# A change to a kernel

A Trainium2 kernel in Tile for eight cores. Each change is traced through the code before it is run; then its result is given, and at the end why.

## The inputs

From the reference program:

~~~python
D_MODEL = 2048
BATCH = 1
SEQ = 512
DEPTH = 1
GRID_W = 64
CTX_LEN = 256
CHUNK = 128
ROWS_PER_CHUNK = CHUNK // GRID_W
MIX_W = D_MODEL
A_WIDTH = MIX_W // 2
A_HEADS = 8
A_HEAD_DIM = A_WIDTH // A_HEADS
B_WIDTH = MIX_W - A_WIDTH
B_HEADS = 4
B_DV = B_WIDTH // B_HEADS
B_DK = B_DV // 2
B_KEY_W = B_HEADS * B_DK
GATE_RANK = 16
GATE_TAU = 16.0
FFN_HIDDEN = -(-8 * D_MODEL // (3 * 256)) * 256
P_IN = 2 * A_WIDTH + 2 * B_KEY_W + 2 * B_WIDTH + 2 * GATE_RANK
EPS = 1e-6
kernel_name = 'hybrid_gmlp_gla_prefix_dit'
_drawn_inputs = setup_float32
def setup_float32(seed: int = 0) -> dict:
    key = jax.random.key(0)
    ks = iter(jax.random.split(key, 32))
    f32 = jnp.float32
    def nrm(shape, scale=1.0):
        return jax.random.normal(next(ks), shape, f32) * scale
    def gain(shape):
        return 1.0 + nrm(shape, 0.05)
    L = DEPTH
    return {
        'x': nrm((BATCH, SEQ, D_MODEL)),
        'c': nrm((BATCH, D_MODEL)),
        'ctx': nrm((BATCH, CTX_LEN, D_MODEL)),
        'c_ctx': nrm((D_MODEL,)),
        'w_mod': nrm((L, D_MODEL, 6 * D_MODEL), 0.5 * D_MODEL ** -0.5),
        'b_mod': nrm((L, 6 * D_MODEL), 0.01),
        'g_pre_mix': gain((L, D_MODEL)),
        'g_post_mix': gain((L, D_MODEL)),
        'g_pre_ffn': gain((L, D_MODEL)),
        'g_post_ffn': gain((L, D_MODEL)),
        'w_in': nrm((L, D_MODEL, P_IN), D_MODEL ** -0.5),
        'gmlp_ln_g': gain((L, A_WIDTH)),
        'gmlp_ln_b': nrm((L, A_WIDTH), 0.01),
        'gmlp_ws': nrm((L, A_HEADS, CHUNK, CHUNK), CHUNK ** -0.5),
        'gmlp_bs': gain((L, A_HEADS, CHUNK)),
        'gla_wd2_fwd': nrm((L, GATE_RANK, B_KEY_W), GATE_RANK ** -0.5),
        'gla_bd_fwd': nrm((L, B_KEY_W), 0.1),
        'gla_wd2_bwd': nrm((L, GATE_RANK, B_KEY_W), GATE_RANK ** -0.5),
        'gla_bd_bwd': nrm((L, B_KEY_W), 0.1),
        'gla_out_g': gain((L, B_WIDTH)),
        'w_out': nrm((L, MIX_W, D_MODEL), MIX_W ** -0.5),
        'w_ffn_in': nrm((L, D_MODEL, 2 * FFN_HIDDEN), D_MODEL ** -0.5),
        'w_ffn_out': nrm((L, FFN_HIDDEN, D_MODEL), FFN_HIDDEN ** -0.5),
    }
def setup_float32(seed=0):
    import zlib
    import numpy as np
    out = dict(_drawn_inputs(seed))
    spreads = {}
    factors = {'ctx': 2.773,
     'c_ctx': 4.233,
     'b_mod': 3.519,
     'g_post_mix': 3.499,
     'g_pre_ffn': 2.853,
     'g_post_ffn': 3.79,
     'gmlp_ln_g': 6.208,
     'gmlp_ln_b': 64.0,
     'gmlp_bs': 6.447,
     'gla_wd2_fwd': 3.473,
     'gla_bd_fwd': 8.0,
     'gla_wd2_bwd': 2.837,
     'gla_bd_bwd': 8.0,
     'gla_out_g': 6.951}
    for name, (base, spread) in spreads.items():
        noise = np.random.default_rng([zlib.crc32(name.encode()), seed]).standard_normal(out[name].shape)
        drawn = base * np.exp(spread * noise) if base else spread * noise
        out[name] = __import__('jax').numpy.asarray(drawn.astype(out[name].dtype))
    for name, factor in factors.items():
        out[name] = (out[name] * factor).astype(out[name].dtype)
    return out
def setup_inputs():
    return {k: jnp.asarray(v).astype(jnp.bfloat16) for k, v in setup_float32(0).items()}
~~~

## The kernel

This version passes the check below. Parts that the changes do not touch are left out, as marked.

~~~python
import contextlib
import numpy as np
import concourse.bass as bass
from concourse import mybir
BF = mybir.dt.bfloat16
F32 = mybir.dt.float32
AF = mybir.ActivationFunctionType
OP = mybir.AluOpType
ORDERED = {mybir.EngineType.Activation, mybir.EngineType.SP, mybir.EngineType.Pool, mybir.EngineType.PE}
RG = [list(range(8))]
D = 2048
KT = 16
EPS = 1e-6
CLAMP = 38.0
HID = 704
DBG = {}
def input_shard_spec():
    return {"w_ffn_out": (None, None, ("core_a", "core_b", "hbm"))}
def _decay_tables():
    t = np.arange(128)
    tabs = np.zeros((128, 2, 640), np.float32)
    for d in range(2):
        def span(lo, hi):
            return ((t >= lo) & (t < hi)).astype(np.float32)
        for i in range(128):
# ... lines 26 to 46 left out
    ident = np.eye(128, dtype=np.float32)
# ... lines 48 to 51 left out
    tot = np.full((128, 1), 1.0 / 16.0, np.float32)
# ... lines 53 to 59 left out
C_ID, C_REP, C_TAB = 0, 128, 256
C_TOT = C_TAB + 1280
C_MF = C_TOT + 2
C_W = C_MF + 256
class Mem:
    def __init__(self, pool):
        self.pool, self.n = pool, 0
    def at(self, off, shape, dt, name):
        return self.pool.tile(list(shape), dt, name=name, tag=name, offset=off)
def kernel(tc, ins, outs):
# ... lines 70 to 79 left out
    pid = nc.sync.partition_id()
    dma = nc.sync.dma_start
    with tc.sbuf_pool(name="small", bufs=1) as sm, tc.sbuf_pool(name="big", bufs=1) as bigp, \
            tc.psum_pool(name="psum", bufs=8) as pp, contextlib.ExitStack() as order:
        order.enter_context(tc.manual_schedule(engines=ORDERED))
        def ps(shape, dt=F32):
            return pp.tile(list(shape), dt, name="ps", tag="ps")
        def t(shape, dt, name, bufs=None):
            if bufs:
                return sm.tile(list(shape), dt, name=name, tag=name, bufs=bufs)
            return sm.tile(list(shape), dt, name=name, tag=name)
        big = Mem(bigp)
        mm = nc.tensor.matmul
# ... lines 93 to 99 left out
        wm2 = big.at(R4, [128, 3, KT, 256], BF, "wm2")
# ... lines 101 to 114 left out
        ident = cst[:, C_ID:C_ID + 128]
        tabs = cst[:, C_TAB:C_TAB + 1280].rearrange("p (d m) -> p d m", d=2)
        wmod = ins["w_mod"]
# ... lines 118 to 120 left out
        W_D, W_K, W_VV, W_V, W_Q = 0, 32, 160, 288, 416
        def ldw(dst0, n, src, parts=1):
            kn = KT // parts
            for p in range(parts):
                dma(out=win[:, kn * p:kn * p + kn, dst0:dst0 + n], in_=wi[0, 128 * kn * p:128 * kn * (p + 1), src].rearrange("(k p) c -> p k c", p=128))
        def ldm(kh, m):
            dma(out=wm1[kh][m][:], in_=wmod[0, 1024 * kh:1024 * kh + 1024, bass.ds(pid * 256 + 2048 * m, 256)].rearrange("(k p) c -> p k c", p=128))
# ... lines 128 to 132 left out
        dma(out=xown[0:64, :], in_=xd[0, bass.ds(pid * 64, 64), :])
        dma(out=xown[64:96, :], in_=cd[0, bass.ds(pid * 32, 32), :])
        ldm(0, 0)
        ldm(0, 1)
        dma(out=rowb[0:2, :], in_=bmod[0, 0:4096].rearrange("(m c) -> m c", c=2048)[:, bass.ds(pid * 256, 256)])
        dma(out=rowb[2:3, :], in_=ins["g_pre_mix"][:, bass.ds(pid * 256, 256)])
        ldm(1, 0)
        ldm(1, 1)
        def ldk(q, n):
            dma(out=win[:, 4 * q:4 * q + 4 * n, W_K:W_K + 128], in_=wi[0, 512 * q:512 * q + 512 * n, bass.ds((pid // 2) * 128 + 2560, 128)].rearrange("(k p) c -> p k c", p=128))
# ... lines 143 to 147 left out
        lbrow = t([1, 128], BF, "lbrow")
        bs = t([1, 128], BF, "bs")
        psel = t([32, 4, 128], BF, "psel")
        rowb2 = t([9, 256], BF, "rowb2")
        xres = t([128, 4, 256], BF, "xres")
# ... lines 153 to 155 left out
        ssall = t([32, 128], BF, "ssall")
        eps_t = t([128, 1], F32, "eps_t")
# ... lines 158 to 162 left out
        ones = ones_t[:]
# ... lines 164 to 166 left out
        def rsqrt(dst, src, n=1):
            nc.gpsimd.tensor_tensor(out=dst, in0=src, in1=half_t[0:src.shape[0], 0:n], op=OP.pow)
# ... lines 169 to 172 left out
        lnexp = lambda: nc.scalar.preload_act_table_set("natural_log_exp_and_others")
# ... lines 174 to 205 left out
        def modulate(k):
            R, h = k // 2, k % 2
            src = xg[k // 4][:, :, k % 4, :]
            for (c0, c1_, w, s0, s1) in ((0, 256, 1, 64, 96), (256, 768, 0, 0, 64)):
                dst = xT[:, k, c0:c1_].rearrange("p (r c) -> p r c", r=8)
                sc, sh = modT[:, R, 4 * h + w:4 * h + w + 1], modT[:, R, 4 * h + 2 + w:4 * h + 3 + w]
                if w == 0 or k % 4 == 3:
                    nc.vector.tensor_scalar(out=dst, in0=src[:, :, s0:s1], scalar1=sc, scalar2=sh, op0=OP.mult, op1=OP.add)
                else:
                    nc.scalar.activation(dst, src[:, :, s0:s1], AF.Identity, scale=sc, bias=sh)
        def send_x(q):
            inc = cc.remote_dma_broadcast_einops(xg[q][:].rearrange("p r k c -> p r (k c)"), xsb[q][:].rearrange("p k c -> p (k c)"), remote_sem=s_x[q], repeat="R p f -> S p R f")
            cc.wait_inc(s_x[q], inc, acquire=[xg[q][:]])
# ... lines 219 to 243 left out
        send_x(2)
        nc.gpsimd.memset(win[0:1, 8, W_K:W_K + 1], 0.0)
        ldk(2, 1)
        modulate(1)
        modulate(2)
        nc.scalar.copy(xsb[3][:], xch[3][:])
        send_x(3)
        nc.gpsimd.memset(win[0:1, 12, W_K:W_K + 1], 0.0)
        ldk(3, 1)
        dma(out=wd2s[0:16, 0:128], in_=ins["gla_wd2_fwd"][0, :, bass.ds((pid // 2) * 128, 128)])
        dma(out=wd2s[16:32, 128:256], in_=ins["gla_wd2_bwd"][0, :, bass.ds((pid // 2) * 128, 128)])
        dma(out=bd[:, 0:128], in_=ins["gla_bd_fwd"][:, bass.ds((pid // 2) * 128, 128)])
        dma(out=bd[:, 128:256], in_=ins["gla_bd_bwd"][:, bass.ds((pid // 2) * 128, 128)])
        ldw(W_Q, 128, bass.ds((pid // 2) * 128 + 2048, 128))
        dma(out=cst[:, 256:C_W], in_=ctab[:, 256:C_W])
        ldw(W_VV, 128, bass.ds(pid * 128 + 3072, 128))
        dma(out=ws[:], in_=ins["gmlp_ws"][0, bass.ds(pid, 1), :, :].rearrange("o i j -> (o i) j"))
        dma(out=lbrow[:], in_=ins["gmlp_ln_b"][:, bass.ds(pid * 128, 128)])
        dma(out=bs[:], in_=ins["gmlp_bs"][0, bass.ds(pid, 1), :])
        dma(out=psel[:], in_=pstab[bass.ds(pid, 1), :, :, :].rearrange("o a n b -> (o a) n b"))
        ldw(W_V, 128, bass.ds(pid * 128 + 1024, 128))
        dma(out=rowb2[0:4, :], in_=bmod[0, 4096:12288].rearrange("(m c) -> m c", c=2048)[:, bass.ds(pid * 256, 256)])
        for m, nm in enumerate(("g_post_mix", "g_pre_ffn", "g_post_ffn")):
            dma(out=rowb2[4 + m:5 + m, :], in_=ins[nm][:, bass.ds(pid * 256, 256)])
        dma(out=rowb2[7:8, 0:128], in_=ins["gla_out_g"][:, bass.ds(pid * 128, 128)])
        dma(out=rowb2[8:9, 0:128], in_=ins["gmlp_ln_g"][:, bass.ds(pid * 128, 128)])
        dma(out=wug[:, :, 0:128], in_=wi[0, :, bass.ds(pid * 128, 128)].rearrange("(k p) c -> p k c", p=128))
        dma(out=wug[:, :, 128:256], in_=wi[0, :, bass.ds(pid * 128 + 4096, 128)].rearrange("(k p) c -> p k c", p=128))
        dma(out=xres[:], in_=xd[0, :, bass.ds(pid * 256, 256)].rearrange("(t p) c -> p t c", p=128))
        for m in range(3):
            dma(out=wm2[:, m, :, :], in_=wmod[0, :, bass.ds(pid * 256 + 2048 * (m + 2), 256)].rearrange("(k p) c -> p k c", p=128))
        dma(out=wout[:], in_=ins["w_out"][0, :, bass.ds(pid * 256, 256)].rearrange("(k p) c -> p k c", p=128))
        GOFF = R5
        for k in range(3, KT):
            modulate(k)
        E1 = [big.at(GOFF + 4096 * d, [128, 4, 4, 128], BF, "E1%d" % d) for d in range(2)]
        EDq = [big.at(GOFF + 8192 + 1024 * d, [128, 4, 128], BF, "EDq%d" % d) for d in range(2)]
# ... lines 281 to 283 left out
        kI = [big.at(GOFF + 16384 + 1536 * d, [128, 6, 128], BF, "kI%d" % d) for d in range(2)]
        kIN = [big.at(GOFF + 19456 + 1536 * d, [128, 6, 128], BF, "kIN%d" % d) for d in range(2)]
        scS = [big.at(GOFF + 22528 + 1024 * d, [128, 4, 128], BF, "scS%d" % d) for d in range(2)]
        Sf = [[big.at(GOFF + 28672 + 2048 * d + 512 * n, [128, 128], F32, "Sf%d%d" % (d, n)) for n in range(4)] for d in range(2)]
        Sb = [big.at(GOFF + 25600 + 1024 * d, [128, 4, 128], BF, "Sb%d" % d) for d in range(2)]
        Sc = [big.at(GOFF + 24576 + 512 * d, [128, 128], F32, "Sc%d" % d) for d in range(2)]
        EC = big.at(GOFF + 27648, [128, 2, 2, 128], BF, "EC")
        Dc = [big.at(GOFF + 28672 + 2048 * d, [128, 4, 128], F32, "Dc%d" % d) for d in range(2)]
        la = big.at(GOFF + 32768, [128, 6, 256], BF, "la")
        kT = big.at(GOFF + 35840, [128, 768], BF, "kT")
        vv = big.at(GOFF + 37376, [128, 6, 128], BF, "vv")
        qT = big.at(GOFF + 38912, [128, 512], BF, "qT")
        def proj(w0, c0, c1_):
            p = ps([128, c1_ - c0])
            for k in range(KT):
                mm(p[:], lhsT=win[:, k, w0:w0 + 128], rhs=xT[:, k, c0:c1_], start=(k == 0), stop=(k == KT - 1))
            return p
        pwm = ps([128, 256])
        def warm(n):
            for i in range(n):
                mm(pwm[:], lhsT=ident, rhs=cst[:, 0:256], start=True, stop=True)
        warm(9)
        pdx, pdc, pkx_, pkc_ = ps([128, 512]), ps([128, 256]), ps([128, 512]), ps([128, 256])
        def dproj(kk):
            for (pd, c0, c1_) in ((pdx, 256, 768), (pdc, 0, 256)):
                for g4 in range(4):
                    k = 4 * kk + g4
                    mm(pd[32 * g4:32 * g4 + 32, :], lhsT=win[:, k, W_D:W_D + 32], rhs=xT[:, k, c0:c1_], start=(kk == 0), stop=(kk == 3), tile_position=(0, 32 * g4))
        def kproj(ka, kb):
            for (pd, c0, c1_) in ((pkc_, 0, 256), (pkx_, 256, 768)):
                for k in range(ka, kb):
                    mm(pd[:], lhsT=win[:, k, W_K:W_K + 128], rhs=xT[:, k, c0:c1_], start=(k == 0), stop=(k == KT - 1))
# ... lines 316 to 342 left out
        def la_exp(pr):
            nc.scalar.activation(azs[pr][:], azs[pr][:], AF.Exp, scale=-1.0)
        def la_ln(pr):
            nc.scalar.activation(azs[pr][:], azs[pr][:], AF.Ln, bias=1.0)
            nc.vector.scalar_tensor_tensor(out=la[:, 2 * pr:2 * pr + 2, :], in0=pls[pr][:], scalar=0.0, in1=azs[pr][:], op0=OP.min, op1=OP.subtract)
# ... lines 348 to 356 left out
        nc.vector.tensor_scalar(out=qT[:], in0=pk[:], scalar1=128.0 ** -0.5, scalar2=None, op0=OP.mult)
        pv = ps([128, 2, 128])
        for n in range(2):
            for k in range(KT):
                mm(pv[:, n, :], lhsT=xT[:, k, 128 * n:128 * n + 128], rhs=win[:, k, W_VV:W_VV + 128], start=(k == 0), stop=(k == KT - 1))
        nc.vector.tensor_copy(vv[:, 0:2, :], pv[:])
        tot = t([128, 2, 6], F32, "tot")
        kTv = kT[:].rearrange("p (n i) -> p n i", n=6)
        kx = kTv[:, 2:6, :]
        qx = qT[:].rearrange("p (n i) -> p n i", n=4)
        vg = t([128, 4, 128], F32, "vg")
        def mul(o, a, b):
            nc.vector.tensor_tensor(out=o, in0=a, in1=b, op=OP.mult)
        def e1(d, n):
            pe = ps([128, 512])
            mm(pe[:], lhsT=la[:, 2 + n, 128 * d:128 * d + 128], rhs=tabs[:, d, 0:512], start=True, stop=True)
            nc.scalar.activation(E1[d][:, n, :, :].rearrange("p g i -> p (g i)"), pe[:], AF.Exp)
        def ed(d):
            pdd = ps([128, 4, 128])
            for n in range(4):
                mm(pdd[:, n, :], lhsT=la[:, 2 + n, 128 * d:128 * d + 128], rhs=tabs[:, d, 512:640], start=True, stop=True)
            nc.vector.tensor_scalar(out=Dc[d][:], in0=pdd[:], scalar1=CLAMP, scalar2=-CLAMP, op0=OP.min, op1=OP.max)
            nc.scalar.activation(EDq[d][:], Dc[d][:], AF.Exp)
            nc.scalar.activation(EDk[d][:], Dc[d][:], AF.Exp, scale=-1.0)
        def vtile(n):
            pv = ps([128, 256])
            c0 = 256 + 128 * n
            for k in range(KT):
                mm(pv[:], lhsT=xT[:, k, c0:c0 + 128], rhs=win[:, k, W_VV:W_VV + 256], start=(k == 0), stop=(k == KT - 1))
            nc.vector.tensor_copy(vv[:, 2 + n, :], pv[:, 0:128])
            nc.scalar.activation(vg[:, n, :], pv[:, 128:256], AF.Gelu_apprx_tanh)
        def muls(d):
            ql, kl = (64, 0) if d == 0 else (0, 64)
            mul(kI[d][:, 2:6, :], kx, E1[d][:, :, 3, :])
            mul(qI[d][:], qx, E1[d][:, :, 2, :])
            mul(qA[d][:], qx[:, :, ql:ql + 64], E1[d][:, :, 0, ql:ql + 64])
            mul(kA[d][:, :, kl:kl + 64], kx[:, :, kl:kl + 64], E1[d][:, :, 0, kl:kl + 64])
            for b in range(2):
                q0 = 64 * b + (32 if d == 0 else 0)
                k0 = 64 * b + (0 if d == 0 else 32)
                mul(qB[d][:, :, b, :], qx[:, :, q0:q0 + 32], E1[d][:, :, 1, q0:q0 + 32])
                mul(kB[d][:, :, b, k0:k0 + 32], kx[:, :, k0:k0 + 32], E1[d][:, :, 1, k0:k0 + 32])
            mul(qD[d][:], qx, EDq[d][:])
            for b in range(4):
                mul(kD[d][:, :, b, 32 * b:32 * b + 32], kx[:, :, 32 * b:32 * b + 32], EDk[d][:, :, 32 * b:32 * b + 32])
        pt_ = ps([128, 2, 6])
        for d in range(2):
            for n in range(6):
                mm(pt_[:, d, n:n + 1], lhsT=la[:, n, 128 * d:128 * d + 128], rhs=cst[:, C_TOT:C_TOT + 1], start=True, stop=True)
        nc.scalar.activation(tot[:], pt_[:], AF.Exp)
        pc = ps([128, 2, 2, 128])
        for d in range(2):
            for n in range(2):
                mm(pc[:, d, n, :], lhsT=la[:, n, 128 * d:128 * d + 128], rhs=tabs[:, d, 384:512], start=True, stop=True)
        nc.scalar.activation(EC[:], pc[:], AF.Exp)
        for d in range(2):
            mul(kI[d][:, 0:2, :], kTv[:, 0:2, :], EC[:, d, :, :])
        for n in range(4):
            e1(0, n)
        ed(0)
        for n in range(4):
            e1(1, n)
        muls(0)
        vtile(0)
        ed(1)
        vtile(1)
        muls(1)
        prb2 = ps([128, 2, 16], BF)
        nc.tensor.transpose(prb2[:, 0, 0:9], rowb2[:, 0:128], ident[0:9, 0:9])
        nc.tensor.transpose(prb2[:, 1, 0:7], rowb2[0:7, 128:256], ident[0:7, 0:7])
        colb2 = t([128, 9, 2], F32, "colb2")
        nc.vector.tensor_copy(colb2[:, 0:7, :].rearrange("p m h -> p h m"), prb2[:, :, 0:7])
        nc.vector.tensor_copy(colb2[:, 7:9, 0], prb2[:, 0, 7:9])
        def trans(d):
            ptr = ps([128, 8, 128], BF)
            need = [0, 1] + ([2, 3, 4] if d == 0 else [3, 4, 5])
            for n in need:
                nc.tensor.transpose(ptr[:, n, :], kI[d][:, n, :], ident)
            lo, hi = need[2], need[4] + 1
            nc.scalar.copy(kIN[d][:, 0:2, :], ptr[:, 0:2, :])
            nc.scalar.copy(kIN[d][:, lo:hi, :], ptr[:, lo:hi, :])
        def states():
            corder = [[0, 1], [1, 0]]
            xorder = [[0, 1, 2, 3], [3, 2, 1, 0]]
            pkc, pkx = [], []
            for d in range(2):
                pkc.append(ps([128, 2, 128]))
                for n in range(2):
                    mm(pkc[d][:, n, :], lhsT=kIN[d][:, n, :], rhs=vv[:, n, :], start=True, stop=True)
                pkx.append(ps([128, 4, 128]))
                for n in xorder[d][0:3]:
                    mm(pkx[d][:, n, :], lhsT=kIN[d][:, 2 + n, :], rhs=vv[:, 2 + n, :], start=True, stop=True)
                nc.scalar.copy(Sc[d][:], pkc[d][:, corder[d][0], :])
            for d in range(2):
                nc.vector.scalar_tensor_tensor(out=Sf[d][xorder[d][0]][:], in0=Sc[d][:], scalar=tot[:, d, corder[d][1]:corder[d][1] + 1], in1=pkc[d][:, corder[d][1], :], op0=OP.mult, op1=OP.add)
            for ii in range(4):
                for d in range(2):
                    n = xorder[d][ii]
                    nc.gpsimd.tensor_copy(Sb[d][:, n, :], Sf[d][n][:])
                    if ii < 3:
                        nc.vector.scalar_tensor_tensor(out=Sf[d][xorder[d][ii + 1]][:], in0=Sf[d][n][:], scalar=tot[:, d, 2 + n:3 + n], in1=pkx[d][:, n, :], op0=OP.mult, op1=OP.add)
        def scores(d):
            psc = ps([128, 4, 128])
            for n in range(4):
                for b in range(4):
                    mm(psc[:, n, 32 * b:32 * b + 32], lhsT=kD[d][:, n, b, :], rhs=qD[d][:, n, 32 * b:32 * b + 32], start=(n == 0 and b == 0), stop=False)
                for b in range(2):
                    q0 = 64 * b + (32 if d == 0 else 0)
                    mm(psc[:, n, q0:q0 + 32], lhsT=kB[d][:, n, b, :], rhs=qB[d][:, n, b, :], start=False, stop=False)
                ql = 64 if d == 0 else 0
                mm(psc[:, n, ql:ql + 64], lhsT=kA[d][:, n, :], rhs=qA[d][:, n, :], start=False, stop=(n == 3))
            msk = cst[:, C_MF + 128 * d:C_MF + 128 * d + 128].unsqueeze(1).to_broadcast([128, 4, 128])
            nc.vector.tensor_tensor(out=scS[d][:], in0=psc[:], in1=msk, op=OP.mult)
        uT = t([128, 4, 128], BF, "uT")
        gh = t([128, 4, 128], BF, "gh")
        G = t([128, 4, 128], F32, "G")
        def ug(n):
            c0 = 256 + 128 * n
            def proj_t(j):
                p = ps([128, 128])
                for k in range(KT):
                    mm(p[:], lhsT=wug[:, k, 128 * j:128 * j + 128], rhs=xT[:, k, c0:c0 + 128], start=(k == 0), stop=(k == KT - 1))
                return p
            p = proj_t(0)
            nc.scalar.activation(uT[:, n, :], p[:], AF.Gelu_apprx_tanh)
            yield
            p = proj_t(1)
            if n == 0:
                e = t([128, 128], F32, "ge")
                nc.scalar.activation(e[:], p[:], AF.Exp, scale=-1.0)
                nc.scalar.activation(e[:], e[:], AF.Ln, bias=1.0)
                nc.scalar.activation(e[:], e[:], AF.Exp, scale=-1.0)
                nc.vector.scalar_tensor_tensor(out=G[:, n, :], in0=e[:], scalar=2.0, in1=p[:], op0=OP.mult, op1=OP.mult)
                yield
                return
            nc.scalar.activation(gh[:, n, :], p[:], AF.Tanh, scale=0.5)
            nc.vector.scalar_tensor_tensor(out=G[:, n, :], in0=gh[:, n, :], scalar=1.0, in1=p[:], op0=OP.add, op1=OP.mult)
            yield
        def steps(g, n=100):
            for _ in range(n):
                if next(g, "end") == "end":
                    return
        order.close()
        order.enter_context(tc.manual_schedule(engines=ORDERED | {mybir.EngineType.DVE}))
        st = t([128, 4, 6], F32, "st")
        def bn(n):
            nc.vector.bn_stats(st[:, n, :], vg[:, n, :])
        vtile(2)
        bn(0)
        bn(1)
        trans(0)
        trans(1)
        vtile(3)
        bn(2)
        wf = ins["w_ffn_in"]
        wfih = [big.at(r, [128, 8, 2 * HID], BF, "wfi%d" % i) for i, r in enumerate((R1, R2))]
        def ldwfi(h, q, part):
            ks = 1024 * h + 512 * q
            for (o, n, so) in (((0, 352, 0),), ((768, 352, 8 * HID),),
                               ((352, 352, 352),), ((1120, 288, 8 * HID + 352), (704, 64, 8 * HID + 640)))[part]:
                dma(out=wfih[h][:, 4 * q:4 * q + 4, o:o + n], in_=wf[0, ks:ks + 512, bass.ds(pid * HID + so, n)].rearrange("(k p) c -> p k c", p=128))
        def gated_ldwfi(*pieces):
            h, q, part = pieces[0]
            o = (0, 768, 352, 1120)[part]
            nc.gpsimd.memset(wfih[h][0:1, 4 * q:4 * q + 4, o:o + 1], 0.0)
            for p in pieces:
                ldwfi(*p)
        for p in ((0, 0, 0), (0, 0, 1)):
            ldwfi(*p)
        pw = ps([128, 128], BF)
        nc.tensor.transpose(pw[:], ws[:], ident)
        wsT = t([128, 128], BF, "wsT")
        wsum = t([1, 128], BF, "wsum")
        nc.vector.tensor_copy(wsT[:], pw[:])
        states()
        pws = ps([1, 128])
        mm(pws[:], lhsT=ones[:, 0:1], rhs=wsT[:], start=True, stop=True)
        nc.scalar.copy(wsum[:], pws[:])
        scores(0)
        scores(1)
        bn(3)
        pb = ps([128, 128])
        mm(pb[:], lhsT=lbrow[:], rhs=wsum[:], start=True, stop=False)
        mm(pb[:], lhsT=ones[0:1, :], rhs=bs[:], start=False, stop=True)
        bsb = t([128, 128], F32, "bsb")
        nc.scalar.copy(bsb[:], pb[:])
        sums = t([128, 4, 4], F32, "sums")
        sg = t([128, 4, 9, 4], F32, "sg")
        nc.vector.memset(sg[:, :, 8, :], 0.0)
        nc.vector.memset(sg[:, :, 8, 0:4:3], EPS)
        for tt in range(4):
            nc.scalar.activation(t([128, 256], BF, "nj", bufs=2)[:], xres[:, tt, :], AF.Square, scale=D ** -0.5, accum_out=sums[:, tt, 3:4])
        mv = t([128, 4, 2], F32, "mv")
        for n in range(4):
            nc.vector.bn_aggr(mv[:, n, :], st[:, n, :])
        outgh = t([128, 1], F32, "outgh")
        nc.vector.tensor_scalar(out=outgh[:], in0=colb2[:, 7, 0:1], scalar1=0.5, scalar2=None, op0=OP.mult)
        vr = t([128, 4], F32, "vr")
        nc.vector.tensor_scalar(out=vr[:], in0=mv[:, :, 1], scalar1=EPS, scalar2=None, op0=OP.add)
        vr2 = t([128, 4], F32, "vr2")
        rsqrt(vr2[:], vr[:], 4)
        u0 = ug(0)
        next(u0)
        lnexp()
        pos = [ps([128, 2, 128]) for i in range(2)]
        sq = big.at(GOFF, [128, 512], BF, "sq")
        pss = ps([4, 128])
        for m in (1, 0):
            for n in (2 * m + 1, 2 * m):
                pon = pos[m][:, n % 2, :]
                for d in range(2):
                    mm(pon, lhsT=vv[:, 2 + n, :], rhs=scS[d][:, n, :], start=(d == 0), stop=False)
                for d in range(2):
                    mm(pon, lhsT=Sb[d][:, n, :], rhs=qI[d][:, n, :], start=False, stop=(d == 1))
            nc.scalar.activation(sq[:, 256 * m:256 * m + 256], pos[m][:].rearrange("p n i -> p (n i)"), AF.Square)
        pmc = ps([128, 8])
        def mod2(m, wt):
            for h in range(2):
                for k in range(KT):
                    mm(pmc[:, 2 * m + h:2 * m + h + 1], lhsT=wt[:, k, 128 * h:128 * h + 128], rhs=cs[:, 0, k:k + 1], start=(k == 0), stop=(k == KT - 1))
        steps(u0)
        for n in (3, 2, 1, 0):
            mm(pss[:], lhsT=sel4[:, 3 - n:7 - n], rhs=sq[:, 128 * n:128 * n + 128], start=(n == 3), stop=(n == 0))
        ssm = big.at(GOFF + 6144, [4, 128], BF, "ssm")
        nc.vector.tensor_copy(ssm[:], pss[:])
        inc = cc.remote_dma_broadcast_einops(ssall[:], ssm[:], remote_sem=s_ss, repeat="R p f -> S (R p) f")
        cc.wait_inc(s_ss, inc, acquire=[ssall[:]])
        gated_ldwfi((0, 1, 0), (0, 1, 1))
        mod2(0, wm2[:, 0, :, :])
        vn = t([128, 4, 128], BF, "vn")
        for n in range(4):
            nc.vector.tensor_scalar(out=vn[:, n, :], in0=vg[:, n, :], scalar1=mv[:, n, 0:1], scalar2=vr2[:, n:n + 1], op0=OP.subtract, op1=OP.mult)
        mcol = t([128, 8], F32, "mcol")
        P1c, S2c, A2c, P3c = [mcol[:, 2 * m:2 * m + 2] for m in range(4)]
        P1, P3 = mpar[:, 0, :], mpar[:, 1, :]
        dg = [t([128, 2, 128], BF, "dg%d" % i) for i in range(2)]
        def row_diag(col):
            for h in range(2):
                nc.vector.tensor_scalar(out=dg[0][:, h, :], in0=ident, scalar1=col[:, h:h + 1], scalar2=None, op0=OP.mult)
                nc.vector.scalar_tensor_tensor(out=dg[1][:, h, :], in0=ident, scalar=col[:, h:h + 1], in1=dg[0][:, h, :], op0=OP.mult, op1=OP.subtract)
        def row_bcast(dst):
            pb_ = ps([128, 2, 128])
            for h in range(2):
                for i in range(2):
                    mm(pb_[:, h, :], lhsT=ones, rhs=dg[i][:, h, :], start=(i == 0), stop=(i == 1))
            nc.scalar.copy(dst, pb_[:].rearrange("p h c -> p (h c)"))
        oR = big.at(GOFF + 1024, [128, 4, 128], F32, "oR")
        rb = big.at(GOFF + 3072, [128, 512], F32, "rb")
        pa = ps([128, 4, 128])
        for n in range(4):
            mm(pa[:, n, :], lhsT=vn[:, n, :], rhs=wsT[:], start=True, stop=True)
        psr = ps([128, 512])
        for n in range(4):
            mm(psr[:, 128 * n:128 * n + 128], lhsT=psel[:, n, :], rhs=ssall[:], start=True, stop=True)
        a1 = vg
        ab = t([128, 4, 2, 128], BF, "ab")
        def mix(lo, hi):
            nc.vector.scalar_tensor_tensor(out=a1[:, lo:hi, :], in0=pa[:, lo:hi, :], scalar=colb2[:, 8, 0:1], in1=bsb[:].unsqueeze(1).to_broadcast([128, hi - lo, 128]), op0=OP.mult, op1=OP.add)
        def gate(n):
            nc.vector.tensor_tensor(out=ab[:, n, 0, :], in0=a1[:, n, :], in1=uT[:, n, :], op=OP.mult)
            nc.vector.tensor_tensor(out=ab[:, n, 1, :], in0=oR[:, n, :], in1=G[:, n, :], op=OP.mult)
        for (lo, hi) in ((0, 1), (1, 2), (2, 4)):
            mix(lo, hi)
            r = rb[:, 128 * lo:128 * hi]
            nc.scalar.activation(r, psr[:, 128 * lo:128 * hi], AF.Ln, scale=1.0 / 256.0, bias=eps_t[:])
            nc.scalar.activation(r, r, AF.Exp, scale=-0.5)
            nc.vector.scalar_tensor_tensor(out=oR[:, lo:hi, :].rearrange("p n i -> p (n i)"), in0=pos[lo // 2][:, lo % 2:lo % 2 + hi - lo, :].rearrange("p n i -> p (n i)"), scalar=outgh[:], in1=r, op0=OP.mult, op1=OP.mult)
            if lo == 0:
                gate(0)
        nc.vector.tensor_tensor(out=P1c, in0=pmc[:, 0:2], in1=colb2[:, 0, :], op=OP.add)
        nc.vector.tensor_tensor(out=P1c, in0=P1c, in1=colb2[:, 4, :], op=OP.mult)
        row_diag(P1c)
        nc.scalar.preload_act_table(AF.Gelu_apprx_tanh)
        steps(ug(1))
        gate(1)
        mod2(1, wm2[:, 1, :, :])
        mod2(2, wm2[:, 2, :, :])
        row_bcast(P1)
        yall = [big.at(R5 + 7168 + 4096 * i, [128, 8, 2, 128], BF, "yall%d" % i) for i in range(4)]
        hall = [big.at(R5 + 23552 + 4096 * i, [128, 8, 2, 128], BF, "hall%d" % i) for i in range(4)]
        x1 = big.at(R6, [128, 4, 256], F32, "x1")
        N0 = R6 + 4096
        ws_ = [big.at(N0 + 1024 * i, [128, 256], F32, "w%d" % i) for i in range(2)]
        hbs = [big.at(N0 + 4096 + 512 * i, [128, 256], BF, "hb%d" % i) for i in range(2)]
# ... lines 641 to 644 left out
        def send_y(tt, cc, sem):
            inc = cc.remote_dma_broadcast_einops(yall[tt][:].rearrange("p r s c -> p r (s c)"), ab[:, tt, :, :].rearrange("p s c -> p (s c)"), remote_sem=sem, repeat="R p f -> S p R f")
            cc.wait_inc(sem, inc, acquire=[yall[tt][:]])
        def y_chain(tt, cc, sem_s, sem_h):
            py = ps([128, 256])
            for k in range(KT):
                mm(py[:], lhsT=yall[tt][:, k % 8, k // 8, :], rhs=wout[:, k, :], start=(k == 0), stop=(k == KT - 1))
            yield
            w = ws_[tt % 2]
            nc.vector.tensor_tensor(out=w[:], in0=py[:], in1=P1, op=OP.mult)
            j = t([128, 256], BF, "nj", bufs=2)
            nc.scalar.activation(j[:], py[:], AF.Square, scale=D ** -0.5, accum_out=sums[:, tt, 0:1])
            j = t([128, 256], BF, "nj", bufs=2)
            nc.scalar.activation(j[:], w[:], AF.Square, scale=D ** -0.5, accum_out=sums[:, tt, 1:2])
            j = t([128, 256], BF, "nk", bufs=1)
            nc.vector.tensor_tensor_reduce(out=j[:], in0=w[:], in1=xres[:, tt, :], scale=2.0 / D, scalar=0.0, op0=OP.mult, op1=OP.add, accum_out=sums[:, tt, 2:3])
            inc = cc.remote_dma_broadcast_einops(sg[:, tt, 0:8, :], sums[:, tt, :], remote_sem=sem_s, repeat="R p f -> S p R f")
            cc.wait_inc(sem_s, inc, acquire=[sg[:, tt, 0:8, :]])
            yield
            sr = t([128, 4], F32, "sr", bufs=2)
# ... lines 665 to 689 left out
        def ffn_in_tile(tt):
            def hmul(pq, off):
                for k in range(KT):
                    mm(pq, lhsT=wfih[k // 8][:, k % 8, off:off + 128], rhs=hall[tt][:, k // 2, k % 2, :], start=(k == 0), stop=(k == KT - 1))
            for i in range(5):
                pab = ps([128, 2, 128])
                hmul(pab[:, 0, :], 128 * i)
                yield
                hmul(pab[:, 1, :], HID + 64 + 128 * i)
                sl = sls[i % 3]
                nc.scalar.activation(sl[:], pab[:, 0, :], AF.Silu)
                nc.vector.tensor_tensor(out=hown[tt][:, i, :], in0=sl[:], in1=pab[:, 1, :], op=OP.mult)
                yield
            pab = ps([128, 128])
            hmul(pab[:], 640)
            sl = sls[2]
            nc.scalar.activation(sl[64:128, :], pab[0:64, :], AF.Silu)
            nc.vector.tensor_tensor(out=hown[tt][64:128, 5, :], in0=sl[64:128, :], in1=pab[64:128, :], op=OP.mult)
            yield
        def send_hid(tt, cc, sem):
            inc = cc.remote_dma_broadcast_einops(hida[tt][:, 0:40, :].rearrange("p (r i) c -> p r (i c)", r=8), hown[tt][:, 0:5, :].rearrange("p i c -> p (i c)"), remote_sem=sem, repeat="R p f -> S p R f")
            for j in range(4):
                inc += cc.remote_dma_broadcast_einops(hida[tt][:, 40 + j, :], hown[tt][64 + 16 * j:80 + 16 * j, 5, :], remote_sem=sem, repeat="R p f -> S (R p) f")
            cc.wait_inc(sem, inc, acquire=[hida[tt][:]])
        c1.__exit__(None, None, None)
        with tc.collective(replica_groups=RG, shared_outs=[sg[:, :, 0:8, :]] + [r[:] for r in yall] + [h[:] for h in hall], sems=12) as cc:
            s_y, s_s, s_h = cc.sems[0:4], cc.sems[4:8], cc.sems[8:12]
            C = [y_chain(tt, cc, s_s[tt], s_h[tt]) for tt in range(4)]
            F = [ffn_in_tile(tt) for tt in range(4)]
            u2, u3 = ug(2), ug(3)
            A, B, Q, H, T = (lambda tt: next(C[tt]),) * 5
            send_y(0, cc, s_y[0])
            gated_ldwfi((1, 0, 0))
            send_y(1, cc, s_y[1])
            nc.vector.tensor_tensor(out=mcol[:, 2:6], in0=pmc[:, 2:6], in1=colb2[:, 1:3, :].rearrange("p m h -> p (m h)"), op=OP.add)
            nc.vector.scalar_tensor_tensor(out=A2c, in0=A2c, scalar=1.0, in1=colb2[:, 5, :], op0=OP.add, op1=OP.mult)
            gated_ldwfi((1, 0, 1))
            A(0)
            B(0)
            gated_ldwfi((1, 1, 0), (1, 1, 1))
            next(u2)
            Q(0)
            steps(u2)
            gate(2)
            send_y(2, cc, s_y[2])
            H(0)
            next(u3)
            T(0)
            A(1)
            B(1)
            steps(u3)
            gate(3)
            send_y(3, cc, s_y[3])
            nc.scalar.preload_act_table(AF.Silu)
            gated_ldwfi((0, 0, 2), (0, 0, 3), (0, 1, 2))
            A(2)
            Q(1)
            B(2)
            H(1)
            steps(F[0], 1)
            T(1)
            A(3)
            gated_ldwfi((0, 1, 3), (1, 0, 2), (1, 0, 3), (1, 1, 2), (1, 1, 3))
            B(3)
            steps(F[0], 1)
            Q(2)
            H(2)
            steps(F[0], 2)
            Q(3)
            H(3)
            steps(F[1], 4)
            T(2)
            steps(F[0], 1)
            T(3)
            wm3 = big.at(R7, [128, KT, 256], BF, "wm3")
            nc.gpsimd.memset(wm3[0:1, 0, 0:1], 0.0)
            dma(out=wm3[:], in_=wmod[0, :, bass.ds(pid * 256 + 2048 * 5, 256)].rearrange("(k p) c -> p k c", p=128))
            nc.gpsimd.memset(wfo[0:1, :, 0:1], 0.0)
            wfv = ins["w_ffn_out"][0].rearrange("(r h) c -> r h c", r=8)
            for r in range(8):
                dma(out=wfo[:, 5 * r:5 * r + 5, :], in_=wfv[r, 0:640, :].rearrange("(i p) c -> p i c", p=128))
            for j in range(4):
                for r in range(8):
                    dma(out=wfo[16 * r:16 * r + 16, 40 + j, :], in_=wfv[r, 640 + 16 * j:656 + 16 * j, :])
            steps(F[0])
            steps(F[1], 2)
            pmc = ps([128, 8])
            mod2(3, wm3)
            nc.vector.tensor_tensor(out=P3c, in0=pmc[:, 6:8], in1=colb2[:, 3, :], op=OP.add)
            nc.vector.tensor_tensor(out=P3c, in0=P3c, in1=colb2[:, 6, :], op=OP.mult)
            row_diag(P3c)
# ... lines 781 to 811 left out
        with tc.collective(replica_groups=RG, shared_outs=[sg3[:]] + [h[:] for h in hida] + [o[:] for o in ofin], sems=13) as cc:
# ... lines 813 to 819 left out
            O = [f_chain(tt, cc, s_3[tt], s_o[tt:tt + 1] if tt < 3 else s_o[3:5]) for tt in range(4)]
# ... lines 821 to 825 left out
~~~

## The check

Each version is built for the chip and then run in the instruction-level simulator with its race detector on. The run must end, and the outputs must be finite and agree with the reference within bounds. A version can fail by a data race, a semaphore race, a deadlock, NaN or inf, wrong values, a read of memory that it has not written, or a refusal by the build. The simulator fills memory that was never written with NaN and refuses most reads of bytes that still belong to an earlier tile. Tile gives a tile its slot at its first write; tiles of one tag take their slots in the order in which the code first writes them, while other ready work may be reordered; a deadlock over slots is found when the kernel is built. The race detector takes semaphore waits and drains, with what follows from them, as order. Queue order serves between TensorE's matmuls and transposes, except in the row-tile case below; on another engine it does not order a compute instruction's write after an earlier compute instruction's read, whatever the distance. It also counts as data races, when nothing orders them, two engines on one PSUM bank and 32-partition quadrant, reads included; two matmuls from different row tiles of one tiling mode into one bank and quadrant; and two Pool instructions in which different Q7 cores both read or both write the same 16 partitions, the cores being counted from each operand's start partition. A wait on an engine's compute instruction covers its earlier compute instructions. Most reads of SBUF or PSUM bytes last written under another tensor's name are refused, padding included.

## Change 1, to the kernel above

~~~diff
--- before.py
+++ after.py
@@ -270,8 +270,10 @@
         dma(out=wug[:, :, 0:128], in_=wi[0, :, bass.ds(pid * 128, 128)].rearrange("(k p) c -> p k c", p=128))
         dma(out=wug[:, :, 128:256], in_=wi[0, :, bass.ds(pid * 128 + 4096, 128)].rearrange("(k p) c -> p k c", p=128))
         dma(out=xres[:], in_=xd[0, :, bass.ds(pid * 256, 256)].rearrange("(t p) c -> p t c", p=128))
-        for m in range(3):
-            dma(out=wm2[:, m, :, :], in_=wmod[0, :, bass.ds(pid * 256 + 2048 * (m + 2), 256)].rearrange("(k p) c -> p k c", p=128))
+        def ldm2(m, k0, k1):
+            dma(out=wm2[:, m, k0:k1, :], in_=wmod[0, 128 * k0:128 * k1, bass.ds(pid * 256 + 2048 * (m + 2), 256)].rearrange("(k p) c -> p k c", p=128))
+        ldm2(0, 0, KT)
+        ldm2(1, 0, KT)
         dma(out=wout[:], in_=ins["w_out"][0, :, bass.ds(pid * 256, 256)].rearrange("(k p) c -> p k c", p=128))
         GOFF = R5
         for k in range(3, KT):
@@ -384,7 +386,7 @@
             for k in range(KT):
                 mm(pv[:], lhsT=xT[:, k, c0:c0 + 128], rhs=win[:, k, W_VV:W_VV + 256], start=(k == 0), stop=(k == KT - 1))
             nc.vector.tensor_copy(vv[:, 2 + n, :], pv[:, 0:128])
-            nc.scalar.activation(vg[:, n, :], pv[:, 128:256], AF.Gelu_apprx_tanh)
+            return lambda: nc.scalar.activation(vg[:, n, :], pv[:, 128:256], AF.Gelu_apprx_tanh)
         def muls(d):
             ql, kl = (64, 0) if d == 0 else (0, 64)
             mul(kI[d][:, 2:6, :], kx, E1[d][:, :, 3, :])
@@ -417,9 +419,9 @@
         for n in range(4):
             e1(1, n)
         muls(0)
-        vtile(0)
+        vact0 = vtile(0)
         ed(1)
-        vtile(1)
+        vact1 = vtile(1)
         muls(1)
         prb2 = ps([128, 2, 16], BF)
         nc.tensor.transpose(prb2[:, 0, 0:9], rowb2[:, 0:128], ident[0:9, 0:9])
@@ -435,26 +437,26 @@
             lo, hi = need[2], need[4] + 1
             nc.scalar.copy(kIN[d][:, 0:2, :], ptr[:, 0:2, :])
             nc.scalar.copy(kIN[d][:, lo:hi, :], ptr[:, lo:hi, :])
-        def states():
-            corder = [[0, 1], [1, 0]]
-            xorder = [[0, 1, 2, 3], [3, 2, 1, 0]]
-            pkc, pkx = [], []
-            for d in range(2):
-                pkc.append(ps([128, 2, 128]))
-                for n in range(2):
-                    mm(pkc[d][:, n, :], lhsT=kIN[d][:, n, :], rhs=vv[:, n, :], start=True, stop=True)
-                pkx.append(ps([128, 4, 128]))
-                for n in xorder[d][0:3]:
-                    mm(pkx[d][:, n, :], lhsT=kIN[d][:, 2 + n, :], rhs=vv[:, 2 + n, :], start=True, stop=True)
-                nc.scalar.copy(Sc[d][:], pkc[d][:, corder[d][0], :])
-            for d in range(2):
-                nc.vector.scalar_tensor_tensor(out=Sf[d][xorder[d][0]][:], in0=Sc[d][:], scalar=tot[:, d, corder[d][1]:corder[d][1] + 1], in1=pkc[d][:, corder[d][1], :], op0=OP.mult, op1=OP.add)
+        corder = [[0, 1], [1, 0]]
+        xorder = [[0, 1, 2, 3], [3, 2, 1, 0]]
+        pkx = []
+        def kv(d, n):
+            mm(pkx[d][:, n, :], lhsT=kIN[d][:, 2 + n, :], rhs=vv[:, 2 + n, :], start=True, stop=True)
+        def ctx_state(d):
+            pkc = ps([128, 2, 128])
+            for n in range(2):
+                mm(pkc[:, n, :], lhsT=kIN[d][:, n, :], rhs=vv[:, n, :], start=True, stop=True)
+            pkx.append(ps([128, 4, 128]))
+            for n in (0, 1, 2) if d == 0 else (2, 1):
+                kv(d, n)
+            nc.scalar.copy(Sc[d][:], pkc[:, corder[d][0], :])
+            nc.vector.scalar_tensor_tensor(out=Sf[d][xorder[d][0]][:], in0=Sc[d][:], scalar=tot[:, d, corder[d][1]:corder[d][1] + 1], in1=pkc[:, corder[d][1], :], op0=OP.mult, op1=OP.add)
+        def states(d):
             for ii in range(4):
-                for d in range(2):
-                    n = xorder[d][ii]
-                    nc.gpsimd.tensor_copy(Sb[d][:, n, :], Sf[d][n][:])
-                    if ii < 3:
-                        nc.vector.scalar_tensor_tensor(out=Sf[d][xorder[d][ii + 1]][:], in0=Sf[d][n][:], scalar=tot[:, d, 2 + n:3 + n], in1=pkx[d][:, n, :], op0=OP.mult, op1=OP.add)
+                n = xorder[d][ii]
+                nc.gpsimd.tensor_copy(Sb[d][:, n, :], Sf[d][n][:])
+                if ii < 3:
+                    nc.vector.scalar_tensor_tensor(out=Sf[d][xorder[d][ii + 1]][:], in0=Sf[d][n][:], scalar=tot[:, d, 2 + n:3 + n], in1=pkx[d][:, n, :], op0=OP.mult, op1=OP.add)
         def scores(d):
             psc = ps([128, 4, 128])
             for n in range(4):
@@ -486,6 +488,7 @@
                 nc.scalar.activation(e[:], p[:], AF.Exp, scale=-1.0)
                 nc.scalar.activation(e[:], e[:], AF.Ln, bias=1.0)
                 nc.scalar.activation(e[:], e[:], AF.Exp, scale=-1.0)
+                yield
                 nc.vector.scalar_tensor_tensor(out=G[:, n, :], in0=e[:], scalar=2.0, in1=p[:], op0=OP.mult, op1=OP.mult)
                 yield
                 return
@@ -501,13 +504,6 @@
         st = t([128, 4, 6], F32, "st")
         def bn(n):
             nc.vector.bn_stats(st[:, n, :], vg[:, n, :])
-        vtile(2)
-        bn(0)
-        bn(1)
-        trans(0)
-        trans(1)
-        vtile(3)
-        bn(2)
         wf = ins["w_ffn_in"]
         wfih = [big.at(r, [128, 8, 2 * HID], BF, "wfi%d" % i) for i, r in enumerate((R1, R2))]
         def ldwfi(h, q, part):
@@ -523,29 +519,39 @@
                 ldwfi(*p)
         for p in ((0, 0, 0), (0, 0, 1)):
             ldwfi(*p)
+        sums = t([128, 4, 4], F32, "sums")
+        sg = t([128, 4, 9, 4], F32, "sg")
+        nc.vector.memset(sg[:, :, 8, :], 0.0)
+        nc.vector.memset(sg[:, :, 8, 0:4:3], EPS)
+        vact0()
+        vact1()
+        scores(0)
+        trans(0)
+        vact2 = vtile(2)
+        bn(0)
+        bn(1)
+        vact2()
+        scores(1)
+        trans(1)
+        ctx_state(0)
+        states(0)
         pw = ps([128, 128], BF)
         nc.tensor.transpose(pw[:], ws[:], ident)
         wsT = t([128, 128], BF, "wsT")
         wsum = t([1, 128], BF, "wsum")
         nc.vector.tensor_copy(wsT[:], pw[:])
-        states()
+        vact3 = vtile(3)
+        bn(2)
+        ctx_state(1)
+        kv(1, 3)
+        states(1)
+        vact3()
+        bn(3)
+        for tt in range(4):
+            nc.scalar.activation(t([128, 256], BF, "nj", bufs=2)[:], xres[:, tt, :], AF.Square, scale=D ** -0.5, accum_out=sums[:, tt, 3:4])
         pws = ps([1, 128])
         mm(pws[:], lhsT=ones[:, 0:1], rhs=wsT[:], start=True, stop=True)
         nc.scalar.copy(wsum[:], pws[:])
-        scores(0)
-        scores(1)
-        bn(3)
-        pb = ps([128, 128])
-        mm(pb[:], lhsT=lbrow[:], rhs=wsum[:], start=True, stop=False)
-        mm(pb[:], lhsT=ones[0:1, :], rhs=bs[:], start=False, stop=True)
-        bsb = t([128, 128], F32, "bsb")
-        nc.scalar.copy(bsb[:], pb[:])
-        sums = t([128, 4, 4], F32, "sums")
-        sg = t([128, 4, 9, 4], F32, "sg")
-        nc.vector.memset(sg[:, :, 8, :], 0.0)
-        nc.vector.memset(sg[:, :, 8, 0:4:3], EPS)
-        for tt in range(4):
-            nc.scalar.activation(t([128, 256], BF, "nj", bufs=2)[:], xres[:, tt, :], AF.Square, scale=D ** -0.5, accum_out=sums[:, tt, 3:4])
         mv = t([128, 4, 2], F32, "mv")
         for n in range(4):
             nc.vector.bn_aggr(mv[:, n, :], st[:, n, :])
@@ -557,7 +563,11 @@
         rsqrt(vr2[:], vr[:], 4)
         u0 = ug(0)
         next(u0)
-        lnexp()
+        pb = ps([128, 128])
+        mm(pb[:], lhsT=lbrow[:], rhs=wsum[:], start=True, stop=False)
+        mm(pb[:], lhsT=ones[0:1, :], rhs=bs[:], start=False, stop=True)
+        bsb = t([128, 128], F32, "bsb")
+        nc.scalar.copy(bsb[:], pb[:])
         pos = [ps([128, 2, 128]) for i in range(2)]
         sq = big.at(GOFF, [128, 512], BF, "sq")
         pss = ps([4, 128])
@@ -574,40 +584,42 @@
             for h in range(2):
                 for k in range(KT):
                     mm(pmc[:, 2 * m + h:2 * m + h + 1], lhsT=wt[:, k, 128 * h:128 * h + 128], rhs=cs[:, 0, k:k + 1], start=(k == 0), stop=(k == KT - 1))
-        steps(u0)
+        lnexp()
+        next(u0)
         for n in (3, 2, 1, 0):
             mm(pss[:], lhsT=sel4[:, 3 - n:7 - n], rhs=sq[:, 128 * n:128 * n + 128], start=(n == 3), stop=(n == 0))
         ssm = big.at(GOFF + 6144, [4, 128], BF, "ssm")
+        vn = t([128, 4, 128], BF, "vn")
+        for n in range(4):
+            nc.vector.tensor_scalar(out=vn[:, n, :], in0=vg[:, n, :], scalar1=mv[:, n, 0:1], scalar2=vr2[:, n:n + 1], op0=OP.subtract, op1=OP.mult)
         nc.vector.tensor_copy(ssm[:], pss[:])
         inc = cc.remote_dma_broadcast_einops(ssall[:], ssm[:], remote_sem=s_ss, repeat="R p f -> S (R p) f")
         cc.wait_inc(s_ss, inc, acquire=[ssall[:]])
-        gated_ldwfi((0, 1, 0), (0, 1, 1))
+        nc.gpsimd.memset(wm2[0:1, 2, 0, 0:1], 0.0)
+        ldm2(2, 0, 8)
+        steps(u0)
         mod2(0, wm2[:, 0, :, :])
-        vn = t([128, 4, 128], BF, "vn")
-        for n in range(4):
-            nc.vector.tensor_scalar(out=vn[:, n, :], in0=vg[:, n, :], scalar1=mv[:, n, 0:1], scalar2=vr2[:, n:n + 1], op0=OP.subtract, op1=OP.mult)
         mcol = t([128, 8], F32, "mcol")
         P1c, S2c, A2c, P3c = [mcol[:, 2 * m:2 * m + 2] for m in range(4)]
         P1, P3 = mpar[:, 0, :], mpar[:, 1, :]
-        dg = [t([128, 2, 128], BF, "dg%d" % i) for i in range(2)]
+        dg = t([128, 2, 128], F32, "dg")
+        onesf = t([128, 128], F32, "onesf")
+        nc.gpsimd.memset(onesf[:], 1.0)
         def row_diag(col):
             for h in range(2):
-                nc.vector.tensor_scalar(out=dg[0][:, h, :], in0=ident, scalar1=col[:, h:h + 1], scalar2=None, op0=OP.mult)
-                nc.vector.scalar_tensor_tensor(out=dg[1][:, h, :], in0=ident, scalar=col[:, h:h + 1], in1=dg[0][:, h, :], op0=OP.mult, op1=OP.subtract)
+                nc.vector.tensor_scalar(out=dg[:, h, :], in0=ident, scalar1=col[:, h:h + 1], scalar2=None, op0=OP.mult)
         def row_bcast(dst):
             pb_ = ps([128, 2, 128])
-            for h in range(2):
-                for i in range(2):
-                    mm(pb_[:, h, :], lhsT=ones, rhs=dg[i][:, h, :], start=(i == 0), stop=(i == 1))
+            mm(pb_[:], lhsT=onesf[:], rhs=dg[:], start=True, stop=True)
             nc.scalar.copy(dst, pb_[:].rearrange("p h c -> p (h c)"))
         oR = big.at(GOFF + 1024, [128, 4, 128], F32, "oR")
         rb = big.at(GOFF + 3072, [128, 512], F32, "rb")
         pa = ps([128, 4, 128])
         for n in range(4):
             mm(pa[:, n, :], lhsT=vn[:, n, :], rhs=wsT[:], start=True, stop=True)
-        psr = ps([128, 512])
+        psr = [ps([128, 128]), ps([128, 384])]
         for n in range(4):
-            mm(psr[:, 128 * n:128 * n + 128], lhsT=psel[:, n, :], rhs=ssall[:], start=True, stop=True)
+            mm(psr[n > 0][:, 128 * n - 128 * (n > 0):128 * n + 128 - 128 * (n > 0)], lhsT=psel[:, n, :], rhs=ssall[:], start=True, stop=True)
         a1 = vg
         ab = t([128, 4, 2, 128], BF, "ab")
         def mix(lo, hi):
@@ -618,7 +630,7 @@
         for (lo, hi) in ((0, 1), (1, 2), (2, 4)):
             mix(lo, hi)
             r = rb[:, 128 * lo:128 * hi]
-            nc.scalar.activation(r, psr[:, 128 * lo:128 * hi], AF.Ln, scale=1.0 / 256.0, bias=eps_t[:])
+            nc.scalar.activation(r, psr[0][:] if lo == 0 else psr[1][:, 128 * lo - 128:128 * hi - 128], AF.Ln, scale=1.0 / 256.0, bias=eps_t[:])
             nc.scalar.activation(r, r, AF.Exp, scale=-0.5)
             nc.vector.scalar_tensor_tensor(out=oR[:, lo:hi, :].rearrange("p n i -> p (n i)"), in0=pos[lo // 2][:, lo % 2:lo % 2 + hi - lo, :].rearrange("p n i -> p (n i)"), scalar=outgh[:], in1=r, op0=OP.mult, op1=OP.mult)
             if lo == 0:
@@ -627,11 +639,13 @@
         nc.vector.tensor_tensor(out=P1c, in0=P1c, in1=colb2[:, 4, :], op=OP.mult)
         row_diag(P1c)
         nc.scalar.preload_act_table(AF.Gelu_apprx_tanh)
-        steps(ug(1))
+        u1 = ug(1)
+        next(u1)
+        mod2(1, wm2[:, 1, :, :])
+        steps(u1)
         gate(1)
-        mod2(1, wm2[:, 1, :, :])
+        row_bcast(P1)
         mod2(2, wm2[:, 2, :, :])
-        row_bcast(P1)
         yall = [big.at(R5 + 7168 + 4096 * i, [128, 8, 2, 128], BF, "yall%d" % i) for i in range(4)]
         hall = [big.at(R5 + 23552 + 4096 * i, [128, 8, 2, 128], BF, "hall%d" % i) for i in range(4)]
         x1 = big.at(R6, [128, 4, 256], F32, "x1")
@@ -719,35 +733,33 @@
             u2, u3 = ug(2), ug(3)
             A, B, Q, H, T = (lambda tt: next(C[tt]),) * 5
             send_y(0, cc, s_y[0])
-            gated_ldwfi((1, 0, 0))
             send_y(1, cc, s_y[1])
             nc.vector.tensor_tensor(out=mcol[:, 2:6], in0=pmc[:, 2:6], in1=colb2[:, 1:3, :].rearrange("p m h -> p (m h)"), op=OP.add)
             nc.vector.scalar_tensor_tensor(out=A2c, in0=A2c, scalar=1.0, in1=colb2[:, 5, :], op0=OP.add, op1=OP.mult)
-            gated_ldwfi((1, 0, 1))
             A(0)
             B(0)
-            gated_ldwfi((1, 1, 0), (1, 1, 1))
+            gated_ldwfi((0, 1, 1), (1, 0, 0))
             next(u2)
             Q(0)
             steps(u2)
+            H(0)
             gate(2)
             send_y(2, cc, s_y[2])
-            H(0)
-            next(u3)
+            A(1)
             T(0)
-            A(1)
+            gated_ldwfi((1, 0, 1), (1, 1, 0), (1, 1, 1))
             B(1)
             steps(u3)
             gate(3)
             send_y(3, cc, s_y[3])
             nc.scalar.preload_act_table(AF.Silu)
             gated_ldwfi((0, 0, 2), (0, 0, 3), (0, 1, 2))
+            Q(1)
             A(2)
-            Q(1)
+            H(1)
             B(2)
-            H(1)
+            T(1)
             steps(F[0], 1)
-            T(1)
             A(3)
             gated_ldwfi((0, 1, 3), (1, 0, 2), (1, 0, 3), (1, 1, 2), (1, 1, 3))
             B(3)
~~~

### Trace

1. Hunks in order.
- 270: `ldm2(m, k0, k1)` replaces the loop of three; `ldm2(0, 0, KT)` and `ldm2(1, 0, KT)` remain there (`wm2`, SP queue).
- 384, 417: `vtile` returns its Gelu as a lambda; `vact0`, `vact1` are held (`vg`, tag `ps`).
- 435: `states` is split into `kv`, `ctx_state(d)`, `states(d)` (`pkx`, `Sc`, `Sf`, `Sb`).
- 486: an extra `yield` in `ug(0)`.
- 501 to 557: `vtile`, `trans`, `scores`, `states`, `bn`, `sums`, `sg`, `pb` are reordered; the first two `ldwfi` now precede `vtile(2)`.
- 574: `vn` moves up; `gated_ldwfi((0, 1, 0), (0, 1, 1))` goes; a memset on `wm2[0:1, 2, 0, 0:1]` and `ldm2(2, 0, 8)` come in; `dg` becomes one F32 tile, `onesf` is new, `psr` becomes two tiles.
- 618, 627: the Ln reads the split `psr`; `ug(1)`, `mod2(1)`, `row_bcast(P1)`, `mod2(2)` are reordered.
- 719: `gated_ldwfi` pieces are regrouped, chain steps reordered, `next(u3)` removed.

2. Does every deferred Gelu still run before its reader? `vact0()` and `vact1()` precede `bn(0)` and `bn(1)`; `vact2()` precedes `bn(2)`; `vact3()` precedes `bn(3)`. Each lambda captures its own `n` and `pv`. All four parts of `st` are written before the `bn_aggr` loop.

3. Do the split state updates read what exists? `ctx_state(0)` calls `kv(0, 0)`, `kv(0, 1)`, `kv(0, 2)`: `kIN[0]` indices 2, 3, 4, which `trans(0)` fills (`need` = 0, 1, 2, 3, 4), and `vv` 2, 3, 4, where index 4 comes from `vtile(2)`, issued before. `ctx_state(1)` uses n = 2 and 1, that is `kIN[1]` 4 and 3 and `vv` 4 and 3; `kv(1, 3)` uses index 5 after `vtile(3)`. `states(1)` then reads `pkx[1]` at n = 3, 2, 1, all written. For d = 0 it reads 0, 1, 2. `pkx` is appended in the order d = 0, d = 1, so the indices agree. Each `kv` is a complete group with `start=True`; by the Trainium skill's PSUM page that clears bits and not data, so the other columns stand.

4. Can the eight `ps` slots close a cycle? Around `vtile(0)`, `ed(1)`, `vtile(1)`, `prb2`, the two `pv` tiles wait for `vact0()` and `vact1()`, and the tiles written between are `pdd` and `prb2`, so at most four are held there, even with `pwm` five. At `scores(0)` the Gelus already precede in the code. At `vtile(3)`: its `pv`, then `pkc`, `pkx[1]`; `pkx[0]` has been read by `states(0)`. At the sum of squares: `pos[0]`, `pos[1]`, the second `p` of `u0`, `pss`: four. After `mod2(0)`: `pos` twice, `pmc`, `pa`, `psr` twice, six. No first write needs a slot whose last reader lies behind that write on its own queue, at these counts.

5. `ug(0)` with the extra `yield`: `next(u0)` runs the u part, the second `next(u0)` runs Exp, Ln, Exp, and `steps(u0)` writes `G[:, 0, :]` by DVE before `gate(0)`. `lnexp()` precedes those. For `u3`, `steps(u3)` runs both parts, so dropping `next(u3)` loses nothing.

6. Are the new operands legal? `dg` F32 `[128, 2, 128]` is a moving operand of 256 columns and `onesf` a 128-column F32 stationary one; the output `pb_` is 1 KiB in one bank. The dtypes match. The Pool memset writes all of `onesf` in SBUF. `row_diag` writes both halves of `dg` before `row_bcast(P1)`. `psr[0]` takes n = 0 at columns 0:128; `psr[1]` takes n = 1 at 0:128, n = 2 at 128:256, n = 3 at 256:384. The Ln for (2, 4) reads 128:384. Correct.

7. Do the earlier `ldwfi` calls endanger `win` or `xT`, still read by `vtile(2)` and `vtile(3)`? The definitions of R1 and R2 are left out. If R1 overlapped one of them, the DMA would have to wait for a release, and no printed PE line before `vtile(3)` needs a later SP transfer. It stays unproved.

8. Who writes `wm2[:, 2, :, :]`? The former loop, m = 0, 1, 2, loaded all 16 k of each. Now `ldm2(0, 0, KT)` covers m = 0, `ldm2(1, 0, KT)` covers m = 1, and the only call with m = 2 is `ldm2(2, 0, 8)`: `wm2[:, 2, 0:8, :]` from rows 0 to 1023 of `w_mod`. The memset writes one element at k = 0. Is there an `ldm2(2, 8, KT)` further on? Hunks 618, 627 and 719 hold none, and unchanged left-out lines cannot call a function that this change introduces. So `wm2[:, 2, 8:16, :]` has no writer under that name.

9. Who reads it? `mod2(2, wm2[:, 2, :, :])` stays. Its loop `for k in range(KT)` gives, for h = 0: k = 0 reads loaded weights, k = 7 the last loaded block, k = 8 `wt[:, 8, 0:128]`, never written; k = 15 likewise. The second h does the same at columns 128:256. That is 8 x 256 bf16, 4096 bytes per partition, read through `lhsT` on TensorE. The destination is `pmc[:, 4:6]`, which the DVE line `out=mcol[:, 2:6], in0=pmc[:, 2:6]` takes into `A2c`. The bytes are either never-filled memory, NaN in the simulator, or those of an earlier tile in R4, whose read is refused. No schedule supplies a writer.

10. The same census for `wfih`. Old list: (0,0,0), (0,0,1), (0,1,0), (0,1,1), (1,0,0), (1,0,1), (1,1,0), (1,1,1), then the parts 2 and 3. New list: (0,0,0), (0,0,1); (0,1,1), (1,0,0); (1,0,1), (1,1,0), (1,1,1); (0,0,2), (0,0,3), (0,1,2); (0,1,3), (1,0,2), (1,0,3), (1,1,2), (1,1,3). That is 15 of 16 pieces: (0,1,0), `wfih[0][:, 4:8, 0:352]`, is gone. `hmul(pab[:, 0, :], 128 * i)` with i = 0 reads `wfih[0][:, k % 8, 0:128]` at k = 4 to 7, so this is a second unwritten read, in `F[0]`, later than the first.

11. Gate check for the remaining pieces: `gated_ldwfi((0, 1, 1), (1, 0, 0))` puts its memset at o = 768 of `wfih[0]`, k 4:8; the DMA overwrites those bytes with 352 columns. The `wm2` memset byte is likewise overwritten by `ldm2(2, 0, 8)`. Both are fine in themselves.

12. Weighing. The reorder of states, scores and tiles closes; the R1 and R2 layout is unproved but shows no fault. Two reads without a writer are certain on every schedule, and the one in `mod2(2)` is met first, before the collective of y. The forecast is a read of unwritten (or another tile's) memory; if the simulator let it through, NaN would follow from it.

Verdict before the run: it reads memory that it has not written, or goes out of bounds (chance of passing: 3 in 100).

### Result

The version read memory that it had not written, or went out of bounds.

~~~text
concourse.bass_interp.WorkerFailure: Worker process crashed during simulation: 1 (exit code 1), 2 (exit code 1), 3 (exit code 1), 4 (exit code 1), 5 (exit code 1), 6 (exit code 1), 7 (exit code 1), 8 (exit code 1)
Worker 1 raised RuntimeError: Attempt to read data for sbuf tensor wm2_107 (id: 6) accessed memory that's uninitialized
(The other workers' errors are in this exception's `raised`, and on stderr.)
~~~

## Trying a fix

Steps 8 and 9 found it: the message's `wm2_107` is `wm2`, whose `[:, 2, 8:16, :]` lacks a load before `mod2(2)`. The repair adds `ldm2(2, 8, KT)` behind the gated first half. Step 10's lost piece (0, 1, 0) returns at the head of its gated group.

~~~diff
--- before.py
+++ after.py
@@ -598,4 +598,5 @@
         nc.gpsimd.memset(wm2[0:1, 2, 0, 0:1], 0.0)
         ldm2(2, 0, 8)
+        ldm2(2, 8, KT)
         steps(u0)
         mod2(0, wm2[:, 0, :, :])
@@ -739,5 +740,5 @@
             A(0)
             B(0)
-            gated_ldwfi((0, 1, 1), (1, 0, 0))
+            gated_ldwfi((0, 1, 0), (0, 1, 1), (1, 0, 0))
             next(u2)
             Q(0)
~~~

The two `ldm2` calls fill all 16 blocks of m = 2 before `mod2(2)`, and `wfih` is back at 16 of 16 pieces. The gate now writes column 0 of blocks 4 to 7, which piece (0, 1, 0) overwrites. No tile or space is added. The remaining risk is a race or wrong value in the reordered part that the first fault hid; it weighs little. Chance of passing: 85 in 100.

The patched version passed the check.

The patch cures the reported fault: `ldm2(2, 8, KT)` writes the eight blocks of `wm2` that had no writer. The patched version was not run on a chip. Both halves of m = 2 now follow one gate, as `ldm2(2, 0, KT)` would. The second half could instead take its own gate further on, with `mod2(2, ...)` moved behind it. The `(0, 1, 0)` hunk was not run alone.

## Why change 1 failed

The deciding rule, that a read of unwritten memory fails a version, comes from the check and was applied by the run. Before the change, the loop over m = 0, 1 and 2 loaded all sixteen k-blocks of each, and `gated_ldwfi((0, 1, 0), (0, 1, 1))` loaded `wfih[0][:, 4:8, 0:352]`. The change drops k-blocks 8 to 15 of m = 2 and that piece, and keeps the readers of both.

By the code a chip would be harmed too: half of the contraction in `mod2(2, ...)` would use whatever SBUF held, and the sums reach `A2c` through `pmc[:, 4:6]`. That was not run.

The trace in hindsight. Steps 8 and 9 decided it, and their recount holds.

Step 4's "six" holds for the tiles it names, which are live together when `psr` is written. It does not follow the later tiles of the tag (both `p` of `u1`, then `pb_`), and it leaves out `pwm`, whose last use may lie in lines left out. Its slot argument is therefore incomplete; that no slot cycle stops the build is settled by the first run, which reached the simulator.

Step 7 rested on the left-out R1 and R2. The patched version keeps those early loads and passed, which settles it for the simulator.

Step 10's census, 15 of 16, is right. The patched version restores the missing piece; the failing run stopped at `wm2`, so no run showed this second fault, and it was not tried alone.

To carry over. When the loads of a tile are split, regrouped or moved, list the ranges per index and check that together they cover every block the reader's loop visits before that reader.
